# A change to a kernel

A Trainium2 kernel in Tile. Each change is traced through the code before it is run; then its result is given, and at the end why.

## The inputs

From the reference program:

~~~python
D_MODEL = 1024
BATCH = 1
SEQ = 1024
DEPTH = 2
GRID_W = 64
N_HEADS = 16
N_KV_HEADS = 4
HEAD_DIM = D_MODEL // N_HEADS
GROUP = N_HEADS // N_KV_HEADS
Q_BLOCK = 128
ROPE_THETA = 10000.0
ATTN_QKV = N_HEADS * HEAD_DIM + 2 * N_KV_HEADS * HEAD_DIM
GLA_HEADS = 4
GLA_DK = D_MODEL // 2 // GLA_HEADS
GLA_DV = D_MODEL // GLA_HEADS
GLA_QK = GLA_HEADS * GLA_DK
GLA_V = GLA_HEADS * GLA_DV
GATE_RANK = 16
GATE_TAU = 16.0
GLA_CHUNK = 64
GLA_IN = 2 * GLA_QK + 2 * GLA_V + 2 * GATE_RANK
D_FF = 4 * D_MODEL
N_MIXERS = 2
N_ATTN = (DEPTH + 1) // 2
N_GLA = DEPTH // 2
EPS = 1e-6
kernel_name = 'hybrid_gqa_axialrope_bigla_sqrelu'
_drawn_inputs = setup_inputs
def setup_inputs(seed: int = 0) -> dict:
    key = jax.random.key(seed)
    ks = jax.random.split(key, 16)
    nrm = lambda k, shape, fan_in: jax.random.normal(k, shape, jnp.float32) * (fan_in ** -0.5)
    gain = lambda k, shape: 1.0 + 0.05 * jax.random.normal(k, shape, jnp.float32)
    return {
        'x': jax.random.normal(ks[0], (BATCH, SEQ, D_MODEL), jnp.float32),
        'norm_mix': gain(ks[1], (DEPTH, D_MODEL)),
        'norm_mlp': gain(ks[2], (DEPTH, D_MODEL)),
        'attn_w_qkv': nrm(ks[3], (N_ATTN, D_MODEL, ATTN_QKV), D_MODEL),
        'attn_q_norm': gain(ks[4], (N_ATTN, HEAD_DIM)),
        'attn_k_norm': gain(ks[5], (N_ATTN, HEAD_DIM)),
        'attn_w_o': nrm(ks[6], (N_ATTN, N_HEADS * HEAD_DIM, D_MODEL), N_HEADS * HEAD_DIM),
        'gla_w_in': nrm(ks[7], (N_GLA, D_MODEL, GLA_IN), D_MODEL),
        'gla_w_gate_up': nrm(ks[8], (N_GLA, 2, GATE_RANK, GLA_QK), GATE_RANK),
        'gla_b_gate': 0.1 * jax.random.normal(ks[9], (N_GLA, 2, GLA_QK), jnp.float32),
        'gla_out_norm': gain(ks[10], (N_GLA, GLA_DV)),
        'gla_w_o': nrm(ks[11], (N_GLA, GLA_V, D_MODEL), GLA_V),
        'mlp_w_in': nrm(ks[12], (DEPTH, D_MODEL, D_FF), D_MODEL),
        'mlp_w_out': nrm(ks[13], (DEPTH, D_FF, D_MODEL), D_FF),
        'final_norm': gain(ks[14], (D_MODEL,)),
    }
def setup_inputs(seed=0):
    import zlib
    import numpy as np
    out = dict(_drawn_inputs(seed))
    spreads = {}
    factors = {'attn_q_norm': 8.0, 'attn_k_norm': 8.0, 'gla_b_gate': 3.001, 'gla_out_norm': 2.938}
    for name, (base, spread) in spreads.items():
        noise = np.random.default_rng([zlib.crc32(name.encode()), seed]).standard_normal(out[name].shape)
        drawn = base * np.exp(spread * noise) if base else spread * noise
        out[name] = __import__('jax').numpy.asarray(drawn.astype(out[name].dtype))
    for name, factor in factors.items():
        out[name] = (out[name] * factor).astype(out[name].dtype)
    return out
~~~

## The kernel

This version passes the check below. Parts that the changes do not touch are left out, as marked.

~~~python
from contextlib import ExitStack
from functools import partial
from types import SimpleNamespace
import concourse.bass as bass
import concourse.tile as tile
from concourse import mybir
from concourse.masks import make_identity
F32 = mybir.dt.float32
F32R = mybir.dt.float32r
AF = mybir.ActivationFunctionType
ALU = mybir.AluOpType
AX = mybir.AxisListType
PSUM = bass.MemoryType.PSUM
DRAM = bass.MemoryType.DRAM
P = 128
D = 1024
S = 1024
KT = D // P
HN = S // 2
HALF = (slice(0, HN), slice(HN, S))
EPS = 1e-6
FF = 4096
NFT = FF // P
NPAIR = NFT // 2
# ... lines 25 to 30 stand in the diff
    def pool_of(stack, name, bufs=1, side=None):
        return stack.enter_context(tc.tile_pool(name=name, bufs=bufs, side=side, reuse_waits="tile"))
# ... lines 33 to 38 stand in the diff
        dram = top.enter_context(tc.tile_pool(name="dram", bufs=1, space=DRAM))
        nc.scalar.preload_act_table_set("natural_log_exp_and_others")
        colt = const.tile([P, NCOL], F32, name="colt")
        nc.sync.dma_start(out=colt, in_=cols)
        gneg = const.tile([P, NCOL], F32, name="gneg")
        nc.vector.tensor_scalar_mul(gneg, colt, -0.5)
        ident = const.tile([P, P], F32, name="ident")
        make_identity(nc, ident)
        ones_f = const.tile([P, P], F32, name="ones_f")
        nc.vector.memset(ones_f, 1.0)
        ones = const.tile([P, P], F32R, name="ones")
        nc.scalar.copy(out=ones, in_=ones_f)
# ... lines 51 to 56 stand in the diff
            nc.scalar.copy(out=hi, in_=src)
            (leng or nc.vector).tensor_tensor(out=lo, in0=src, in1=hi.bitcast(F32), op=ALU.subtract)
        def load_w(src, pool=None, tag="w", n=D):
            raw = env.raw.tile([P, D], F32, tag="raw", name="raw")
            nc.sync.dma_start(out=raw[:, :n], in_=src)
            pl = pool or wpool
            wh = pl.tile([P, D], F32R, tag=tag + "h", name=tag + "h")
            wl = pl.tile([P, D], F32R, tag=tag + "l", name=tag + "l")
            split(wh[:, :n], wl[:, :n], raw[:, :n])
            return wh, wl
# ... lines 67 to 70 left out
        def proj(tag, w, x, half):
            ps = bank(tag)
            for k in range(KT):
                ks = slice(k * P, k * P + P)
                mm3(ps, w[0][:, ks], w[1][:, ks], x[0][k][half], x[1][k][half], k == 0, k == KT - 1)
            return ps
        def halves(n):
            return [[None, None] for _ in range(n)]
        def newton(x, n, out=None):
            w = x.shape[-1]
            r0 = env.tmp.tile([P, HN], F32, tag="rs_r", name="rs_r")[:, :w]
            nc.scalar.activation(out=r0, in_=x, func=AF.Ln, bias=epst, scale=1.0 / n)
            nc.scalar.activation(out=r0, in_=r0, func=AF.Exp, scale=-0.5)
            t = env.tmp.tile([P, HN], F32, tag="rs_t", name="rs_t")[:, :w]
# ... lines 85 to 89 left out
        class SumSquares:
            def __init__(self, eng):
                self.eng, self.acc = eng, None
            def add(self, part, sq=None):
                sq = sq or env.tmp.tile([P, HN], F32, tag="sq", name="sq", bufs=2)[:, : part.shape[-1]]
                nc.scalar.activation(out=sq, in_=part, func=AF.Square)
                if self.acc is not None:
                    self.eng.tensor_tensor(out=sq, in0=self.acc, in1=sq, op=ALU.add)
                self.acc = sq
            def parts(self, ah=None, al=None):
                ah = ah or env.tmp.tile([P, HN], F32R, tag="sqh", name="sqh")
                al = al or env.tmp.tile([P, HN], F32R, tag="sql", name="sql")
                split(ah, al, self.acc)
                self.acc = ah, al
            def total(self, mat, tag="c"):
                if not isinstance(self.acc, tuple):
                    self.parts()
                ps = bank(tag)
                nc.tensor.matmul(ps, mat, self.acc[0], start=True, stop=False)
                nc.tensor.matmul(ps, mat, self.acc[1], start=False, stop=True)
                return ps
            def rms(self, n, out=None):
                return newton(self.total(ones), n, out)
        def gain_split(h, g, xh, xl, k, half, sums=None):
            xh[k][half] = big.tile([P, HN], F32R, tag="hi", name="xh")
            xl[k][half] = big.tile([P, HN], F32R, tag="lo", name="xl")
            gk = colt[:, g + k : g + k + 1]
            nc.scalar.activation(out=xh[k][half], in_=h, func=AF.Copy, scale=gk)
            if sums:
                sums.add(h)
            nc.vector.scalar_tensor_tensor(out=xl[k][half], in0=h, scalar=gk, in1=xh[k][half].bitcast(F32), op0=ALU.mult, op1=ALU.subtract)
        def by_token(r, half, rt):
            ps = bank("c")
            for i in range(4):
                nc.tensor.transpose(ps[:, i * P : i * P + P], r[:, i * P : i * P + P], ident)
            nc.scalar.activation(out=rt[:, half * 4 : half * 4 + 4], in_=ps.rearrange("p (a b) -> p a b", b=P)[:, :, 0], func=AF.Copy, scale=-0.5)
# ... lines 126 to 132 stand in the diff
            xh, xl, xr = halves(KT), halves(KT), halves(KT)
            rx = pool.tile([P, 2, HN], F32, name="rx")
            rx2 = pool.tile([P, 2, HN], F32, name="rx2")
            rt = const.tile([P, NCH], F32, name="rt")
            xstack = at.enter_context(ExitStack())
            xpool = pool_of(xstack, "xpool", 16)
            wk = [load_w(wqk[8])]
            for half in range(2):
                for k in range(KT):
                    xr[k][half] = xpool.tile([P, HN], F32, tag="xr", name="xr")
                    nc.sync.dma_start(out=xr[k][half], in_=xT[k][:, HALF[half]])
                if half == 0:
                    wk.append(load_w(wqk[9]))
# ... lines 146 to 149 left out
            xsums = [SumSquares(nc.vector) for _ in range(2)]
            wq = [load_w(wqk[i]) for i in range(2)]
            def x_squares(half):
                for k in range(KT):
                    xsums[half].add(xr[k][half], xr[k][half])
                xsums[half].parts(*[pool.tile([P, HN], F32R, tag=f"qo{2 * half + i}", name="xsq") for i in range(2)])
            tabs = pool.tile([P, 2, S], F32, name="tabs")
            nc.sync.dma_start(out=tabs, in_=rope[:, : 2 * S].rearrange("p (a b) -> p a b", a=2))
            def x_norm(half):
                xsums[half].rms(D, rx[:, half])
# ... lines 160 to 164 left out
            xstack.close()
# ... lines 166 to 168 left out
            def load_v(i):
                wvv.append(load_w(wv[i]))
            hooks += [lambda: None] * 3 + [partial(load_v, i) for i in range(2)]
            apool = pool_of(right, "apool", side="right")
            va = apool.tile([P, NCH, 2, 3, 64], F32R, name="va")
            vb = apool.tile([P, NCH, 2, 3, 64], F32R, name="vb")
            kp = pool_of(right, "kp", 2, side="right")
            qps = [pool_of(right, "qp", 1, side="right")]
            sp = pool_of(right, "sp", 2, side="right")
            kst, q1, q2, mx = {}, {}, {}, {}
            def load_k(g):
                a = kp.tile([P, S], F32R, tag="k1", name="k1")
                b = kp.tile([65, S], F32R, tag="k2", name="k2")
                rows = slice(g * 32, g * 32 + 32)
# ... lines 183 to 188 left out
            def load_q(h):
# ... lines 190 to 192 left out
                src, rows = q_dram[h // 4], slice((h % 4) * 32, (h % 4) * 32 + 32)
                for i in range(4):
                    nc.sync.dma_start(out=a[i * 32 : i * 32 + 32].bitcast(F32), in_=src[i % 2, rows])
# ... lines 196 to 213 left out
            blk_f = pool.tile([P, HN], F32, tag="t2", name="blk_f")[:, :P]
            nc.sync.dma_start(out=blk_f, in_=rope[:, 2 * S :])
            nc.scalar.copy(out=blk, in_=blk_f)
            def qk_tile(t, w=None):
                w = w or [load_w(wqk[2 * t]), load_w(wqk[2 * t + 1])]
                ga, gb = (C_KA, C_KB) if t == 4 else (C_QA, C_QB)
                for half in range(2):
# ... lines 221 to 224 left out
                    sums = SumSquares(nc.vector)
# ... lines 226 to 238 left out
            def products(half, a, b):
                cc, ss = tabs[:, 0, HALF[half]], tabs[:, 1, HALF[half]]
                out = []
                for i, (u, v, op) in enumerate(((a, b, ALU.subtract), (b, a, ALU.add))):
                    t1 = pool.tile([P, HN], F32, tag=f"t1{i}", name="t1", bufs=2)
                    t2 = pool.tile([P, HN], F32, tag="t2", name="t2")
# ... lines 245 to 249 left out
            def rotate(t, half, sums, ab, out):
                sl = HALF[half]
# ... lines 252 to 279 left out
                    vft = env.tmp.tile([P, HN], F32, tag="sq", name="vf", bufs=2)
# ... lines 281 to 296 left out
            oh, ol = halves(KT), halves(KT)
# ... lines 298 to 300 left out
            def scores(h, half, c):
                g, cs, sl = h // 4, slice(c * P, c * P + P), HALF[half]
                ps = bank("a")
                nc.tensor.matmul(ps, kst[g][0][:, cs], q1[h][:, sl], start=True, stop=False)
                nc.tensor.matmul(ps, kst[g][1][:, cs], q2[h][:, sl], start=False, stop=True)
                p = pp.tile([P, HN], F32, tag="p", name="p", bufs=3)
                phh = pp.tile([P, HN], F32R, tag="ph", name="ph")
# ... lines 308 to 314 left out
                (nc.vector if c % 2 == 0 else nc.gpsimd).tensor_tensor(out=pll, in0=p, in1=phh.bitcast(F32), op=ALU.subtract)
                queue.append((h, half, c, phh, pll))
            def values():
                h, half, c, phh, pll = queue.pop(0)
                g = h // 4
                if c == 0:
                    out_bank[0] = bank("c")
                po = out_bank[0]
                two = slice(g % 2, g % 2 + 2)
# ... lines 324 to 327 left out
                if h % 2 == 0:
                    oh[h // 2][half] = big.tile([P, HN], F32R, tag="hi", name="oh")
                    ol[h // 2][half] = big.tile([P, HN], F32R, tag="lo", name="ol")
                dst_h, dst_l = oh[h // 2][half], ol[h // 2][half]
                r0 = env.tmp.tile([P, HN], F32, tag="rs_r", name="r0")
                tt = env.tmp.tile([P, HN], F32, tag="rs_t", name="tt")
                top_, bot = slice(0, 64), slice(64, P)
# ... lines 335 to 342 left out
                src = r0
                if rows != orow:
                    nc.scalar.copy(out=tt[rows], in_=r0[orow])
                    src = tt
                nc.vector.tensor_tensor(out=dst_l[rows], in0=src[rows], in1=dst_h[rows].bitcast(F32), op=ALU.subtract)
            out_bank = [None]
            unit = 16
            for step in range(256):
                h = step // 16
                scores(h, step // 8 % 2, step % 8)
                while unit < min(256, step + LEAD):
# ... lines 354 to 356 left out
                            load_k(n // 4)
                        load_q(n)
                    max_step(n, i)
                    if i == 15:
                        max_end(n)
# ... lines 362 to 367 stand in the diff
        h_dram = dram.tile([KT, P, S], F32, name="h_dram")
        def mm_into(ps, parts, start):
            for i, (wh, wl, xh, xl) in enumerate(parts):
                nc.tensor.matmul(ps, wh, xh, start=start and i == 0, stop=False, skip_group_check=not start)
# ... lines 372 to 395 stand in the diff
                split(wh, wl, src)
                return wh, wl
        def relu_sq(t, src):
            nc.scalar.activation(out=t, in_=src, func=AF.Relu)
            nc.scalar.activation(out=t, in_=t, func=AF.Square)
        B11, B21, B22, T1, T2, T3, T4 = range(7)
        RIGHT = {"P1": B11, "P2": B21, "P3": B22, "P4": T4, "P5": T1, "P6": T2, "P7": T3}
        def mlp_in(win, x, hx, hid, hid_dram):
            blocks = win.rearrange("(j i a) p (b n) -> j a b p i n", i=2, a=2, b=2)
            ngr = NPAIR // 2
# ... lines 406 to 414 stand in the diff
                pl = hx if g < 2 and nm == "s1" else hid
                return pl.tile([P, HN], F32, tag="hx", name=nm)
            def run(g, p):
                wh, wl = factors.pop((g, p))
                xs = x[RIGHT[p]]
                if p == "P1":
                    alpha[g] = [bank("a") for _ in range(2)]
                if p in ("P2", "P5"):
                    beta[g] = [bank("b") for _ in range(2)]
                for i in range(2):
                    ps = (alpha if p in ("P1", "P6", "P7", "P4") else beta)[g][i]
                    parts = []
                    for k in range(4):
                        ks = slice(i * HN + k * P, i * HN + k * P + P)
                        parts.append((wh[:, ks], wl[:, ks], xs[0][k], xs[1][k]))
                    mm_into(ps, parts, p in ("P1", "P2", "P5"))
                    t = tiles.setdefault((g, i), {})
                    if p in ("P1", "P6", "P5"):
                        nm = {"P1": "s1", "P6": "s2", "P5": "s5"}[p]
                        t[nm] = tile_of(g, nm)
                        nc.scalar.copy(out=t[nm], in_=ps)
                    elif p in ("P2", "P7", "P3"):
                        c = t[{"P2": "s1", "P7": "s5", "P3": "s2"}[p]]
                        nc.vector.tensor_tensor(out=c, in0=ps, in1=c, op=ALU.add)
                        relu_sq(c, c)
                        if p == "P2":
                            store(g, i, B11, c)
                        elif p == "P7":
                            store(g, i, B22, c)
                        else:
                            h11, h22 = t["s1"], t["s5"]
                            t1 = tile_of(g, "t1")
                            nc.vector.tensor_tensor(out=t1, in0=c, in1=h11, op=ALU.subtract)
                            store(g, i, T1, t1)
                            t["t2"] = t2 = tile_of(g, "t2")
                            nc.vector.tensor_tensor(out=t2, in0=h22, in1=t1, op=ALU.subtract)
                            store(g, i, T2, t2)
                            nc.vector.tensor_tensor(out=c, in0=h22, in1=c, op=ALU.subtract)
                            store(g, i, T3, c)
                    else:
                        c = tile_of(g, "h21")
                        relu_sq(c, ps)
                        store(g, i, B21, c)
# ... lines 458 to 471 stand in the diff
                        weights[g, sub] = Weights(partial(lambda j, r, c: blocks[j, c, r], 2 * g + sub), raw2 if sub else env.raw)
            def load(g, p, sub):
                loads[g, p, sub] = t = hst.tile([P, 2, HN], F32, tag="hst", name="hst")
                j = 4 * g + 2 * sub
                nc.sync.dma_start(out=t, in_=hid_dram[RIGHT[p], j : j + 2].rearrange("i p n -> p i n"))
            def prep(g, p, sub):
                t = loads.pop((g, p, sub))
                w = weights[g, sub].factor(p)
                xs = []
                for i in range(2):
                    hi = big.tile([P, HN], F32R, tag="hi", name="hh")
                    lo = big.tile([P, HN], F32R, tag="lo", name="hl")
                    split(hi, lo, t[:, i])
                    xs.append((hi, lo))
                factors[g, p, sub] = w, xs
            def parts(f, m, sl=slice(0, HN)):
                (wh, wl), xs = f
                out = []
                for i in range(2):
                    ms = slice(i * HN + m * P, i * HN + m * P + P)
                    out.append((wh[:, ms], wl[:, ms], xs[i][0][:, sl], xs[i][1][:, sl]))
                return out
            DST = {"P1": (0, 0), "P2": (0, 0), "P6": (0, 1), "P7": (4, 1), "P4": (4, 0), "P5": (4, 1), "P3": (0, 1)}
            LAST = {"P2": 0, "P4": 0, "P5": 1, "P3": 1}
            def run(g, p, sub):
                if p == "P1" and sub == 0:
                    alpha[g] = [bank("a") for _ in range(4)]
                if p in ("P2", "P5") and sub == 0:
                    beta[g] = [bank("b" if m < 2 else "c") for m in range(4)]
                chain = (alpha if p in ("P1", "P6", "P7", "P4") else beta)[g]
                start = p in ("P1", "P2", "P5")
                row, half = DST[p]
# ... lines 504 to 509 stand in the diff
                        return
                    for q in range(2):
# ... lines 512 to 522 stand in the diff
                            done(row + m, half)
            steps = [(g, p, sub) for g in range(ngr) for p in ("P1", "P2", "P6", "P7", "P4", "P5", "P3") for sub in range(2)]
            return steps, begin, load, prep, run
        class Finish:
            quarters = True
            def __init__(self, ht, pool):
# ... lines 529 to 534 stand in the diff
                per = HN // n
                for k0 in range(0, KT, per):
                    y = self.pool.tile([P, HN], F32, tag="y", name="y", bufs=2)
                    for i in range(per):
                        k = k0 + i
                        h = self.ht[k][half][:, sl]
                        if eng is nc.vector:
                            eng.scalar_tensor_tensor(out=y[:, i * n : i * n + n], in0=h, scalar=gneg[:, C_FIN + k : C_FIN + k + 1], in1=ro, op0=ALU.mult, op1=ALU.mult)
                            continue
                        nc.scalar.activation(out=h, in_=h, func=AF.Copy, scale=gneg[:, C_FIN + k : C_FIN + k + 1])
                        eng.tensor_tensor(out=y[:, i * n : i * n + n], in0=h, in1=ro, op=ALU.mult)
                    o = slice(half * HN + sl.start, half * HN + sl.stop)
                    nc.sync.dma_start(out=yT[k0 : k0 + per, :, o].rearrange("a p n -> p a n"), in_=y.rearrange("p (a n) -> p a n", a=per))
            def square(self, m, half, sl):
                sq = self.pool.tile([P, HN // 2], F32, tag="s2", name="sq", bufs=5)
                nc.scalar.activation(out=sq, in_=self.ht[m][half][:, sl], func=AF.Square)
                return sq
            def __call__(self, m, half, sl=None):
# ... lines 553 to 559 stand in the diff
                        s = slice(q * 256, q * 256 + 256)
                        sq = self.square(m, 1, s)
                        if m > 4:
                            nc.gpsimd.tensor_tensor(out=sq, in0=self.seg[q], in1=sq, op=ALU.add)
                        self.seg[q] = sq
                    return
                q = sl.start // 256
                sq = self.square(m, 1, sl)
                if m < 3:
# ... lines 569 to 578 stand in the diff
                self.ht = ht
# ... lines 580 to 596 stand in the diff
                    hp = pool_of(mid, "hp", side="right")
                    scratch = mid.enter_context(ExitStack())
                    env.tmp = pool_of(scratch, "tmpr", side="right")
                    big2 = pool_of(one, "big2", 8)
                    ht = halves(KT)
                    x = [([None] * 4, [None] * 4) for _ in range(7)]
                    r = [None, None]
                    def xsplit(what, k, t, pool):
                        x[what][0][k] = pool.tile([P, HN], F32R, tag="hi", name="xh")
                        x[what][1][k] = pool.tile([P, HN], F32R, tag="lo", name="xl")
                        split(x[what][0][k], x[what][1][k], t)
                    def mid_norm(half, sums):
                        r[half] = sums.rms(D, wpool.tile([P, HN], F32, tag="ro", name="rm", bufs=2))
                    def normed(k, half):
                        t = ht[k][half]
# ... lines 612 to 627 stand in the diff
                            nc.sync.dma_start(out=hm_dram[m][:, HALF[half]], in_=h)
                            for _ in range(2):
# ... lines 630 to 681 stand in the diff
                    for m in range(KT):
                        ht[m][half] = hp.tile([P, HN], F32, name=f"h{m}_{half}")
                done = Finish(ht, pool_of(ph, "fin", side="right")) if last else Next(ht)
                steps, begin, load, prep, run = mlp_out(wout, hid_dram, ht, raw2, hst, done)
                begin(0)
                for st in steps[:2]:
                    load(*st)
                for row, half in ((0, 0), (0, 1), (4, 1), (4, 0)):
                    for m in range(row, row + 4):
                        nc.sync.dma_start(out=ht[m][half], in_=hm_dram[m][:, HALF[half]])
                prep(*steps[0])
                for n, st in enumerate(steps):
                    if n + 2 < len(steps):
                        load(*steps[n + 2])
                    if n + 1 < len(steps):
                        prep(*steps[n + 1])
                    if st[1:] == ("P6", 0):
                        begin(st[0] + 1)
                    run(*st)
# ... lines 701 to 711 stand in the diff
            cm = gc.tile([P, 2 * P], F32, name="cm")
            nc.sync.dma_start(out=cm, in_=cmat)
            mask = cm[:, :P].bitcast(mybir.dt.uint32)
            diag = cm[:, P:]
            zt = gc.tile([98, S], F32R, name="zt")
            rt = gc.tile([P, NCH], F32, name="rt")
            nc.scalar.activation(out=zt[96:98].rearrange("p (a b) -> p a b", b=P), in_=ones_f[96:98, None].to_broadcast([2, NCH, P]), func=AF.Copy)
            def log_sigmoid(ps, out=None):
# ... lines 720 to 725 left out
                nc.vector.scalar_tensor_tensor(out=o, in0=four(ps), scalar=0.0, in1=four(e), op0=ALU.min, op1=ALU.subtract)
                return o
            def in_proj(hd, late=None):
                first = hd == 0
                graw = g2.tile([98, 256], F32, tag="graw", name="graw", bufs=1)
                gt = g2.tile([98, 256], F32R, tag="gt", name="gt", bufs=1)
# ... lines 732 to 734 left out
                nc.vector.tensor_tensor(out=gt[64:98], in0=graw[64:98], in1=gt[64:98].bitcast(F32), op=ALU.subtract)
                kt = g2.tile([P, S], F32, tag="kt", name="kt")
                qt = g2.tile([P, S], F32, tag="qt", name="qt", bufs=1)
                def feat(t, w, half, scale):
                    ps = proj("a" if first else "b", w, x, half)
                    if norms and t is qt:
                        norms.pop(0)()
                    nc.vector.scalar_tensor_tensor(
                        out=t[:, HALF[half]], in0=ps, scalar=-0.5 * scale, in1=rg[half], op0=ALU.mult, op1=ALU.mult)
                wq = load_w(gqk[2 * hd]) if first else None
                wk = load_w(gqk[2 * hd + 1])
# ... lines 746 to 753 left out
                def logits(d, half):
                    ps = bank("c")
                    nc.tensor.matmul(ps, gt[:, d * P : d * P + P], zt[:, HALF[half]], start=True, stop=True)
                    c4 = slice(half * 4, half * 4 + 4)
                    log_sigmoid(ps, lg[:, d, c4, 1:])
                    for c in range(half * 4, half * 4 + 4):
                        nc.vector.tensor_tensor_scan(out=lg[:, d, c, 1:], data0=ones_f, data1=lg[:, d, c, 1:], initial=0.0, op0=ALU.mult, op1=ALU.add)
# ... lines 761 to 764 left out
                    nc.vector.tensor_tensor(out=ex[:, :, c4, 2], in0=lg[:, :, c4, P], in1=lg[:, :, c4, 64], op=ALU.subtract)
# ... lines 766 to 769 left out
                def low_rank(c, z):
                    cs = slice(c * P, c * P + P)
                    pt = bank("c")
# ... lines 773 to 827 left out
            def sweep_back(qt, kt, lg, v):
# ... lines 829 to 845 left out
                def weights(c):
# ... lines 847 to 877 left out
            def gate_out(hd, half, sr, po):
                sl = HALF[half]
                sums = SumSquares(nc.vector)
                for e in range(2):
                    sums.add(po[e])
                r = sums.rms(256)
                for e in range(2):
                    y = env.tmp.tile([P, HN], F32, tag="sq", name="y", bufs=2)
                    nc.vector.scalar_tensor_tensor(out=y, in0=po[e], scalar=gneg[:, C_OUT + e : C_OUT + e + 1], in1=r, op0=ALU.mult, op1=ALU.mult)
                    nc.vector.tensor_tensor(out=y, in0=y, in1=sr[e][:, sl], op=ALU.mult)
                    if hd == 3:
                        k = 2 * hd + e
                        gh[k][half] = big.tile([P, HN], F32R, tag="hi", name="og")
                        gl[k][half] = big.tile([P, HN], F32R, tag="lo", name="og")
                        split(gh[k][half], gl[k][half], y)
                        continue
                    yh = env.tmp.tile([P, HN], F32R, tag="sqh", name="yh")
                    yl = env.tmp.tile([P, HN], F32R, tag="sql", name="yl")
                    split(yh, yl, y)
                    nc.sync.dma_start(out=og_dram[0, 2 * hd + e, :, sl], in_=yh.bitcast(F32))
                    nc.sync.dma_start(out=og_dram[1, 2 * hd + e, :, sl], in_=yl.bitcast(F32))
            def sweep_out(hd, v, sr, qe, am, sb_, kf, ex):
                late, state, sfs = None, [None], {}
                def states(c):
                    st = state[0]
                    if c < NCH - 1:
                        pk = bank("c")
# ... lines 905 to 915 left out
                for half in range(2):
                    po = [bank("a") for _ in range(2)]
                    for ci in range(4):
# ... lines 919 to 923 left out
                        for e in range(2):
                            es = slice(e * P, e * P + P)
# ... lines 926 to 934 left out
            late = None
            gh, gl = halves(KT), halves(KT)
            for hd in range(4):
                qt, kt, lg, v = cur
# ... lines 939 to 944 stand in the diff
                                dst[k][half] = big.tile([P, HN], F32R, tag=tag, name="og")
                                nc.sync.dma_start(out=dst[k][half].bitcast(F32), in_=og_dram[i, k, :, HALF[half]])
                late = sweep_out(hd, v, sr, *core)
# ... lines 948 to 955 stand in the diff
    g = lambda n: np.asarray(inp[n])
    def tiles(w):
        m = w.shape[1] // P
        return f(w.reshape(KT, P, m, P).transpose(2, 1, 0, 3).reshape(m, P, D))
    def moving(w):
        return f(w.reshape(2, 4, P, 256).transpose(0, 2, 1, 3).reshape(2, P, D))
    out = {"xT": f(g("x")[0].T.reshape(KT, P, S))}
# ... lines 963 to 966 left out
    for t in range(4):
        for part in (0, 16):
            cq.append(np.concatenate([(4 * t + j) * 64 + dim + part for j in range(4)]))
    for part in (0, 16):
        cq.append(np.concatenate([1024 + j * 64 + dim + part for j in range(4)]))
    out["wqk"] = tiles(w[:, np.concatenate(cq)])
    out["wv"] = moving(w[:, 1280:])
    out["wo"] = tiles(g("attn_w_o")[0])
    out["win0"] = tiles(g("mlp_w_in")[0])
    out["wout0"] = f(g("mlp_w_out")[0].reshape(NFT, P, D))
# ... lines 977 to 990 left out
    out["gwo"] = tiles(g("gla_w_o")[0])
    out["win1"] = tiles(g("mlp_w_in")[1])
    out["wout1"] = f(g("mlp_w_out")[1].reshape(NFT, P, D))
    cols = np.zeros((P, NCOL), np.float32)
    for c, v in ((C_MIX0, g("norm_mix")[0]), (C_MLP0, g("norm_mlp")[0]), (C_MIX1, g("norm_mix")[1]),
                 (C_MLP1, g("norm_mlp")[1]), (C_FIN, g("final_norm")), (C_OUT, g("gla_out_norm")[0])):
# ... lines 997 to 1005 left out
    blk = np.kron(np.eye(4), np.ones((32, 32)))
# ... lines 1007 to 1011 left out
_OUT = (KT, P, S)
def kernel(**inputs):
# ... lines 1014 to 1020 left out
    for name, a in _layout(inputs).items():
        arrays[f"in_{name}_dram"] = a
        args.append(nc.dram_tensor(f"in_{name}_dram", a.shape, _mybir.dt.from_np(a.dtype), kind="ExternalInput").ap())
    args.append(nc.dram_tensor("out_dram", _OUT, F32, kind="ExternalOutput").ap())
# ... lines 1025 to 1028 left out
~~~

## The check

Each version is built for the chip and then run in the instruction-level simulator with its race detector on. The run must end, and the outputs must be finite and agree with the reference within bounds. A version can fail by a data race, a semaphore race, a deadlock, NaN or inf, wrong values, a read of memory that it has not written, or a refusal by the build. The simulator fills memory that was never written with NaN and refuses most reads of bytes that still belong to an earlier tile. Tile gives a tile its slot at its first write; tiles of one tag take their slots in the order in which the code first writes them, while other ready work may be reordered; a deadlock over slots is found when the kernel is built.

## Change 1, to the kernel above

~~~diff
--- before.py
+++ after.py
@@ -25,6 +25,7 @@
 NCH = S // P
 LEAD = 22
 LAG = 3
+LATER = 150
 C_MIX0, C_MLP0, C_MIX1, C_MLP1, C_FIN, C_QA, C_QB, C_KA, C_KB, C_OUT, NCOL = 0, 8, 16, 24, 32, 40, 41, 42, 43, 44, 46
 def trunk_kernel(tc, xT, wqk, wv, wo, win0, wout0, gqk, gv, gvz, gr, gate, gwo, win1, wout1, cols, rope, cmat, yT):
     nc = tc.nc
@@ -33,6 +34,7 @@
     with ExitStack() as top:
         const = pool_of(top, "const")
         env = SimpleNamespace()
+        wraw = pool_of(top, "wraw", 2)
         wpool = pool_of(top, "wpool", 3)
         big = pool_of(top, "big", 16)
         psum = top.enter_context(tc.tile_pool(name="psum", bufs=1, space=PSUM))
@@ -51,6 +53,12 @@
         epst = const.tile([P, 1], F32, name="epst")
         nc.vector.memset(epst, EPS)
         PS_BUFS = {"a": 4, "b": 2, "c": 2}
+        class Turns:
+            def __init__(self, *pools):
+                self.order, self.n = [p for p, k in pools for _ in range(k)], 0
+            def tile(self, *a, **k):
+                self.n += 1
+                return self.order[(self.n - 1) % len(self.order)].tile(*a, **k)
         def bank(tag):
             return psum.tile([P, HN], F32, tag=tag, name="ps_" + tag, bufs=PS_BUFS[tag])
         def split(hi, lo, src, leng=None):
@@ -126,7 +134,7 @@
         kv_dram = dram.tile([4, P, S], F32, name="kv_dram")
         q_dram = [dram.tile([4, P, S], F32, name=f"q_dram{t}") for t in range(4)]
         with ExitStack() as at:
-            env.raw, env.tmp = pool_of(at, "wraw", 2), pool_of(at, "tmp")
+            env.raw, env.tmp = wraw, pool_of(at, "tmp")
             right = at.enter_context(ExitStack())
             ph0 = at.enter_context(ExitStack())
             pool = pool_of(ph0, "ph0")
@@ -362,6 +370,9 @@
                     unit += 1
                 if len(queue) > LAG:
                     values()
+                if step == 200:
+                    ahead = [load_w(wo[m]) for m in range(3)]
+            begun = [proj("b", ahead[m], (oh, ol), 0) for m in range(2)]
             while queue:
                 values()
             right.close()
@@ -372,24 +383,29 @@
                 nc.tensor.matmul(ps, wh, xl, start=False, stop=False, skip_group_check=not start)
                 nc.tensor.matmul(ps, wl, xh, start=False, stop=i == len(parts) - 1, skip_group_check=not start)
         class Weights:
-            def __init__(self, block, pool):
+            def __init__(self, block, pool, order=("11", "12", "21", "22")):
                 self.block, self.pool = block, pool
                 self.raw = {}
-                for rc in ("11", "12", "21", "22"):
-                    self.load(rc)
-            def load(self, rc):
-                self.raw[rc] = t = self.pool.tile([P, D], F32, tag="raw", name="raw")
-                nc.sync.dma_start(out=t.rearrange("p (i n) -> p i n", i=2), in_=self.block(int(rc[0]) - 1, int(rc[1]) - 1))
-            def factor(self, p):
-                raw = self.raw
-                if p == "P6":
+                self.load(*order)
+            def load(self, *order):
+                for rc in order:
+                    self.raw[rc] = t = self.pool.tile([P, D], F32, tag="raw", name="raw")
+                    nc.sync.dma_start(out=t.rearrange("p (i n) -> p i n", i=2), in_=self.block(int(rc[0]) - 1, int(rc[1]) - 1))
+            def combine(self, reload=True):
+                if "S1" not in self.raw:
+                    raw = self.raw
                     a11, a12, a21, a22 = (raw.pop(k) for k in ("11", "12", "21", "22"))
                     nc.vector.tensor_tensor(out=a22, in0=a21, in1=a22, op=ALU.add)
                     nc.vector.tensor_tensor(out=a21, in0=a11, in1=a21, op=ALU.subtract)
                     nc.vector.tensor_tensor(out=a11, in0=a22, in1=a11, op=ALU.subtract)
                     nc.vector.tensor_tensor(out=a12, in0=a12, in1=a11, op=ALU.subtract)
                     raw.update(S1=a22, S2=a11, S3=a21, S4=a12)
-                    self.load("22")
+                    if reload:
+                        self.load("22")
+            def factor(self, p):
+                raw = self.raw
+                if p not in ("P1", "P2"):
+                    self.combine()
                 src = raw[{"P1": "11", "P2": "12", "P3": "S4", "P4": "22", "P5": "S1", "P6": "S2", "P7": "S3"}[p]]
                 wh = wpool.tile([P, D], F32R, tag="wh", name="wh")
                 wl = wpool.tile([P, D], F32R, tag="wl", name="wl")
@@ -406,9 +422,15 @@
             weights, factors, alpha, beta, tiles = {}, {}, {}, {}, {}
             def begin(g):
                 if g < ngr:
-                    weights[g] = Weights(lambda r, c: blocks[g, r, c], env.raw)
+                    weights[g] = Weights(lambda r, c: blocks[g, r, c], env.raw, ("11", "12") if g == 1 else ("22", "11", "21", "12"))
             def prep(g, p):
                 factors[g, p] = weights[g].factor(p)
+            def combine():
+                weights[0].combine(False)
+                begin(1)
+            def reload():
+                weights[0].load("22")
+                weights[1].load("22", "21")
             def store(g, i, what, t):
                 nc.sync.dma_start(out=hid_dram[what, 2 * g + i], in_=t)
             def tile_of(g, nm):
@@ -458,14 +480,15 @@
                         t4 = tile_of(g, "t4")
                         nc.vector.tensor_tensor(out=t4, in0=c, in1=t["t2"], op=ALU.subtract)
                         store(g, i, T4, t4)
-            rest = ("P6", "P5", "P7", "P3", "P4")
+            rest = ("P5", "P6", "P7", "P3", "P4")
             steps = [(g, p) for g in (0, 1) for p in ("P1", "P2")] + [(g, p) for g in (0, 1) for p in rest]
             steps += [(g, p) for g in range(2, ngr) for p in ("P1", "P2") + rest]
-            return steps, begin, prep, run
+            return steps, begin, prep, run, combine, reload
         def mlp_out(wout, hid_dram, ht, raw2, hst, done):
             blocks = wout.rearrange("(j i a) p (b n) -> j a b p i n", i=2, a=2, b=2)
             ngr = NPAIR // 4
             weights, factors, alpha, beta, loads = {}, {}, {}, {}, {}
+            ends = done.ends
             def begin(g):
                 if g < ngr:
                     for sub in range(2):
@@ -504,6 +527,9 @@
                 def drain(m, sl=slice(0, HN)):
                     h = ht[row + m][half][:, sl]
                     nc.vector.tensor_tensor(out=h, in0=chain[m][:, sl], in1=h, op=ALU.add)
+                def close():
+                    while ends:
+                        ends.pop(0)()
                 f = factors[g, p, sub]
                 if g == ngr - 1 and p == "P3" and done.quarters:
                     if sub == 0:
@@ -512,11 +538,15 @@
                         sl = slice(q * 256, q * 256 + 256)
                         for m in range(4):
                             mm_into(chain[m][:, sl], parts(factors[g, p, 0], m, sl) + parts(f, m, sl), False)
+                            if m == 1:
+                                close()
                             drain(m, sl)
                             done(m, half, sl)
+                    close()
                     return
                 for m in range(4):
                     mm_into(chain[m], parts(f, m), start and sub == 0)
+                    close()
                     if sub:
                         drain(m)
                         if g == ngr - 1 and p in LAST:
@@ -529,6 +559,7 @@
                 self.ht, self.pool, self.late = ht, pool, None
                 self.sums = SumSquares(nc.gpsimd)
                 self.seg = {}
+                self.ends = []
             def norm(self, half, sl, ps, eng):
                 n = sl.stop - sl.start
                 ro = newton(ps, D, wpool.tile([P, HN], F32, tag="ro", name="ro", bufs=2)[:, :n])
@@ -553,7 +584,8 @@
                 if half == 0:
                     self.sums.add(self.ht[m][0])
                     if m == KT - 1:
-                        self.norm(0, slice(0, HN), self.sums.total(ones, "a"), nc.gpsimd)
+                        self.sums.parts()
+                        self.ends.append(lambda: self.norm(0, slice(0, HN), self.sums.total(ones, "a"), nc.gpsimd))
                     return
                 if m >= 4:
                     for q in range(2):
@@ -569,10 +601,12 @@
                     nc.vector.tensor_tensor(out=sq, in0=self.seg[q], in1=sq, op=ALU.add)
                     self.seg[q] = sq
                     return
-                ps = bank("a")[:, :256]
-                nc.tensor.matmul(ps, ones_f, self.seg[q], start=True, stop=False)
-                nc.tensor.matmul(ps, ones_f, sq, start=False, stop=True)
-                self.norm(1, sl, ps, nc.vector)
+                def end():
+                    ps = bank("a")[:, :256]
+                    nc.tensor.matmul(ps, ones_f, self.seg[q], start=True, stop=False)
+                    nc.tensor.matmul(ps, ones_f, sq, start=False, stop=True)
+                    self.norm(1, sl, ps, nc.vector)
+                self.ends.append(end)
         class Next:
             quarters = False
             def __init__(self, ht):
@@ -580,17 +614,18 @@
                 self.x = halves(KT), halves(KT)
                 self.sums = [SumSquares(nc.gpsimd) for _ in range(2)]
                 self.ro = [None, None]
+                self.ends = []
             def __call__(self, m, half, sl=None):
                 h = self.ht[m][half]
                 gain_split(h, C_MIX1, *self.x, m, half, self.sums[half])
                 nc.sync.dma_start(out=h_dram[m][:, HALF[half]], in_=h)
             def norm_of(self, half):
                 self.ro[half] = self.sums[half].rms(D, wpool.tile([P, HN], F32, tag="ro", name="ro", bufs=2))
-        def layer_rest(w, src, o, gcol, win, wout, last):
+        def layer_rest(w, src, o, gcol, win, wout, last, ahead, begun):
             hid_dram = dram.tile([7, NPAIR, P, HN], F32, name=f"hid_dram{last}")
             hm_dram = dram.tile([KT, P, S], F32, name=f"hm_dram{last}")
             with ExitStack() as ph:
-                env.raw = pool_of(ph, "mraw", 6)
+                env.raw = Turns((wraw, 2), (pool_of(ph, "mraw", 4), 4))
                 with ExitStack() as one:
                     hx = pool_of(one, "hx", 4, side="right")
                     mid = one.enter_context(ExitStack())
@@ -612,16 +647,22 @@
                         nc.vector.scalar_tensor_tensor(out=t, in0=t, scalar=gneg[:, gcol + k : gcol + k + 1], in1=r[half], op0=ALU.mult, op1=ALU.mult)
                         return t
                     todo = []
+                    hid_pool = []
+                    steps, begin, prep, run, combine, reload = mlp_in(win, x, hx, SimpleNamespace(tile=lambda *a, **k: hid_pool[0].tile(*a, **k)), hid_dram)
+                    weights_ahead = iter(steps)
                     for half in range(2):
                         sums = SumSquares(nc.vector if half else nc.gpsimd)
                         for m in range(KT):
                             if half and m == 2:
                                 mid_norm(0, first)
                                 todo = list(range(KT))
-                            wm = load_w(w[m])
+                            if ahead:
+                                wm = ahead.pop(0)
+                            else:
+                                wm = load_w(w[m])
                             xr = hx.tile([P, HN], F32, tag="hx", name="xr")
                             nc.sync.dma_start(out=xr, in_=src[m][:, HALF[half]])
-                            ps = proj("b" if m % 4 == 0 else "a", wm, o, half)
+                            ps = begun.pop(0) if begun else proj("b" if m % 4 == 0 else "a", wm, o, half)
                             h = ht[m][half] = hp.tile([P, HN], F32, name=f"h{m}_{half}")
                             nc.vector.tensor_tensor(out=h, in0=ps, in1=xr, op=ALU.add)
                             sums.add(h)
@@ -630,52 +671,56 @@
                                 if todo:
                                     k = todo.pop(0)
                                     xsplit(B11 if k < 4 else B21, k % 4, normed(k, 0), big2)
+                            if half and m == 5:
+                                ahead = [load_w(w[i]) for i in (6, 7)]
+                                begin(0)
+                            if half and m == 6:
+                                prep(*next(weights_ahead))
+                                prep(*next(weights_ahead))
+                                combine()
                         first = sums
-                    hid_pool = []
-                    steps, begin, prep, run = mlp_in(win, x, hx, SimpleNamespace(tile=lambda *a, **k: hid_pool[0].tile(*a, **k)), hid_dram)
-                    begin(0)
-                    weights_ahead = iter(steps)
-                    prep(*next(weights_ahead))
-                    prep(*next(weights_ahead))
                     mid_norm(1, first)
                     ramp = iter(steps)
-                    begin(1)
                     for _ in range(2):
                         run(*next(ramp))
-                    for k in range(4):
-                        b11, b21, b12, b22 = ht[k][0], ht[4 + k][0], normed(k, 1), normed(4 + k, 1)
-                        nc.vector.tensor_tensor(out=b11, in0=b12, in1=b11, op=ALU.subtract)
-                        t2 = env.tmp.tile([P, HN], F32, tag="sq", name="t2", bufs=2)
-                        nc.vector.tensor_tensor(out=t2, in0=b22, in1=b11, op=ALU.subtract)
-                        xsplit(T2, k, t2, big)
-                        nc.vector.tensor_tensor(out=b21, in0=b21, in1=t2, op=ALU.subtract)
                     for _ in range(2):
                         prep(*next(weights_ahead))
+                    for k in range(4):
+                        normed(k, 1)
+                        nc.vector.tensor_tensor(out=ht[k][0], in0=ht[k][1], in1=ht[k][0], op=ALU.subtract)
+                        xsplit(T1, k, ht[k][0], big)
+                    for _ in range(2):
                         run(*next(ramp))
+                    prep(*next(weights_ahead))
+                    reload()
                     for k in range(4):
-                        xsplit(T1, k, ht[k][0], big)
-                    for k in range(4):
-                        nc.vector.tensor_tensor(out=ht[k][1], in0=ht[4 + k][1], in1=ht[k][1], op=ALU.subtract)
-                        xsplit(T3, k, ht[k][1], big)
-                    for k in range(4):
-                        xsplit(B22, k, ht[4 + k][1], big)
-                    scratch.close()
-                    big3 = pool_of(one, "big3", 4)
-                    for k in range(4):
-                        xsplit(T4, k, ht[4 + k][0], big3)
+                        t2 = env.tmp.tile([P, HN], F32, tag="sq", name="t2", bufs=2)
+                        nc.vector.tensor_tensor(out=t2, in0=normed(4 + k, 1), in1=ht[k][0], op=ALU.subtract)
+                        xsplit(T2, k, t2, big)
+                        nc.gpsimd.tensor_tensor(out=ht[4 + k][0], in0=ht[4 + k][0], in1=t2, op=ALU.subtract)
+                    prep(*next(weights_ahead))
+                    with tc.high_priority(offset=-LATER):
+                        for k in range(4):
+                            nc.gpsimd.tensor_tensor(out=ht[k][1], in0=ht[4 + k][1], in1=ht[k][1], op=ALU.subtract)
+                            xsplit(T3, k, ht[k][1], big)
+                        for k in range(4):
+                            xsplit(B22, k, ht[4 + k][1], big)
+                        scratch.close()
+                        big3 = pool_of(one, "big3", 4)
+                        for k in range(4):
+                            xsplit(T4, k, ht[4 + k][0], big3)
                     mid.close()
                     hid_pool.append(pool_of(one, "hid", 16, side="right"))
-                    prep(*next(weights_ahead))
                     for g, p in ramp:
-                        ahead = next(weights_ahead, None)
-                        if ahead:
-                            prep(*ahead)
-                        if p == "P6":
+                        nxt = next(weights_ahead, None)
+                        if nxt:
+                            prep(*nxt)
+                        if p == "P5":
                             begin(g + 1) if g else None
                         run(g, p)
                 env.tmp = pool_of(ph, "tmp2", side="right")
+                raw2 = pool_of(ph, "raw2", 6)
                 hst = pool_of(ph, "hst", 3)
-                raw2 = pool_of(ph, "raw2", 6)
                 hp = pool_of(ph, "hacc", side="right")
                 ht = halves(KT)
                 for half in range(2):
@@ -701,11 +746,11 @@
                 if last:
                     return
                 return done.x, done.ro, [partial(done.norm_of, half) for half in range(2)]
-        x, rg, norms = layer_rest(wo, xT, (oh, ol), C_MLP0, win0, wout0, False)
+        x, rg, norms = layer_rest(wo, xT, (oh, ol), C_MLP0, win0, wout0, False, ahead, begun)
         og_dram = dram.tile([2, KT, P, S], F32, name="og_dram")
         with ExitStack() as ph:
             xh, xl = x
-            env.raw, env.tmp = pool_of(ph, "wraw", 2), pool_of(ph, "tmp")
+            env.raw, env.tmp = wraw, pool_of(ph, "tmp")
             g1 = pool_of(ph, "g1")
             gc = pool_of(ph, "gc")
             g2 = pool_of(ph, "g2", 2)
@@ -939,6 +984,7 @@
                 core = sweep_back(qt, kt, lg, v)
                 sr = silu_r(hd)
                 if hd == 3:
+                    ahead = [load_w(gwo[m]) for m in range(3)]
                     for half in range(2):
                         for k in range(6):
                             for i, dst, tag in ((0, gh, "hi"), (1, gl, "lo")):
@@ -948,8 +994,9 @@
                 if hd + 1 < 4:
                     cur = in_proj(hd + 1, late)
                 else:
+                    begun = [proj("b", ahead[m], (gh, gl), 0) for m in range(2)]
                     late()
-        layer_rest(gwo, h_dram, (gh, gl), C_MLP1, win1, wout1, True)
+        layer_rest(gwo, h_dram, (gh, gl), C_MLP1, win1, wout1, True, ahead, begun)
 def _layout(inp):
     import numpy as np
     f = lambda a: np.ascontiguousarray(np.asarray(a, dtype=np.float32))
~~~

### Trace

1. The hunks, in order.
- `LATER = 150`; `wraw` (2 slots of [P, D]) becomes a top-level pool; `Turns` hands `tile()` calls round several pools.
- Attention: `env.raw = wraw`; at step 200 three `load_w(wo[m])`; after the loop two `proj("b", ...)` before the queue drains.
- `Weights`: load order is an argument; `combine` is split out of P6; `factor` combines for anything but P1 and P2.
- `mlp_in`: new load orders, `combine`, `reload`; `rest` starts with P5.
- `mlp_out`: `close()` runs postponed `ends`; `Finish` postpones its norms.
- `layer_rest`: Turns(wraw 2, mraw 4), early weight loads, right operands rebuilt in a new order, some at lowered priority; `raw2` and `hst` swap.
- GLA: `env.raw = wraw`, three `gwo` tiles ahead, two projections before `late()`.

2. Attention projections. `proj` half 0 reads `oh[0..7][0]`. Is `oh[7][0]` written? `h = step // 16`, half is `step // 8 % 2`, so head 15 half 0 is steps 240 to 247. With LAG 3, the queue after step 255 holds 253, 254, 255, all half 1. Step 247 was consumed by `values()` at step 250. Both 64-row parts exist.

3. Banks there. Remaining `values()` calls use the open `out_bank`, tag "c"; scores use "a". The two "b" banks stay held until the additions in `layer_rest`. The score-max work has `unit` at 256 by step 234, so no later allocation comes from it. `wpool` has 3 "wh" slots, filled by wo 0, 1, 2; no printed line loads a weight between step 200 and the end. `ahead.pop(0)` at m=0, 1, 2 matches `begun` at m=0, 1 and `proj` at m=2. At m=4 the third "b" bank waits only for m=0's addition. Closed.

4. `wpool` at the end of the output projection. At half 1, m=5 the slots hold w5, then w6 and w7. After m=6, P1 takes w5's slot, P2 takes w6's; w7 stays for m=7. `(1,P1)` is prepared after two runs and takes w7's slot, `(1,P2)` that of `(0,P1)`, and P5 that of `(0,P2)`. Every holder's reader is traced earlier. No cycle.

5. Raw slots, the main suspicion: can the split of six slots into 2 + 4 deadlock? `load_w` calls through Turns: half 0 m=3..7 is 5, half 1 m=0..5 is 6, w6 and w7 are 2, making indices 0..12. Positions 0, 1 are wraw, 2..5 mraw.
- begin(0): "22" is 13 → pos 1 wraw; "11" 14, "21" 15, "12" 16 → mraw.
- combine(False) makes S1=13, S2=14, S3=15, S4=16 in place, after P1 and P2 were split from "11" and "12".
- begin(1): "11" 17 → mraw (fourth), "12" 18 → wraw; index 12, w7's raw, is freed by its split.
- reload: g0 "22" 19 → wraw, where S1 is free since `(0,P5)` was prepared just before. g1 "22" 20 → mraw waits for S2, read by the P6 prep; "21" 21 waits for S3, read by the P7 prep.
Neither prep needs indices 20 or 21, so both waits end.

6. Later trips. In trip `(0,P3)` the prep is `(1,P5)`: combine needs 17, 18, 20, 21, all loaded; its reload 22 → mraw takes S4 of g0, read by the `(0,P3)` prep. At `(1,P5)`, begin(2) takes 23 mraw, 24 wraw (free since `(0,P4)`), 25 wraw (waits for g1's S4, read by `(1,P3)`'s prep), 26 mraw. From then on each group takes five consecutive positions mod 6, so at most 2 fall in wraw and at most 4 in mraw: a group never exhausts its own pool. The previous group's tiles are all released by its own preps, which precede the new group's. The last group follows the same rule.

7. `mlp_out` uses P6, P7, P4, P5, P3, so "22" is needed before S1 and S4 are freed. Could its reload be stuck behind them? The five tiles are at five distinct positions, so the argument of step 6 covers it. `raw2` has six plain slots.

8. Does `factor` find every key? g0: P1 "11", P2 "12", S1..S4 after combine, "22" from `reload`. g1: "21" and "22" come from `reload` before `(1,P5)`. `src = raw[...]` does not pop, so "S1" keeps combine from repeating.

9. P5 before P6. P5 starts beta and copies to s5; P6 adds to alpha (P1+P6) and copies to s2; P7 reads s5, P3 adds to beta and reads s2. All producers precede. P5 takes two "b" banks freed by P2's additions; alpha holds four "a" for g 0 and 1. s5 goes to `hid`, appended before the ramp loop.

10. Right operands. B12 is normed once, T1 = B12 - B11 into `ht[k][0]`; B22 is normed once, T2 = B22 - T1, T4 = B21 - T2, T3 = B22 - B12. The signs match the removed lines. The new GpSimd subtractions have SBUF operands only, which suits the Trainium skill's GPSIMD page (no PSUM access). `big` "hi" gets T1, T2, T3, B22: 16 tiles, in slots of finished `o` tiles. Does lower priority cause a cycle? T4 needs `big3` and the closed `tmpr`; `hid` needs `hp` released by T3, B22 and T4. None of these needs `wpool` or raw tiles, so no loop forms. The handling of a negative offset is not printed.

11. `Finish`, half 0. At P4 sub 1, m=3, `parts()` is issued and a closure appended. It runs in P5 sub 0 after m=0. `total` finds a tuple and takes bank "a"; the alpha banks were last read by P4's drains, beta holds b, b, c, c. The skill's PSUM page warns that a `first_mm` clears the bits of its whole bank; this sum has its own bank, so beta's bits survive. In-place scaling touches `ht[k][0]`, while P5 and P3 add to half 1.

12. `Finish`, half 1. At q=0, m=3 `end` is appended and runs at q=1, m=1. `end` reads `self.seg[0]`; only `seg[1]` changes meanwhile. "s2" tiles live: seg[0], the q0 sq, old seg[1], and the new q1 m=0 sq: 4 of 5. The last `close()` runs the q=1 norm, so all of yT is written. `ends` is one list object, mutated in place; `Next` leaves it empty.

13. GLA end. `proj` half 0 needs `gh[6..7][0]` from `gate_out(3, 0)`. `sweep_out` returns a postponed piece, presumably half 1; the deciding lines are left out. `gate_out` itself uses bank "c", so the held "b" banks do not block it. Tiles k<6 are loaded before. The three `ahead` weights meet no later printed `load_w`.

14. Space: wraw was 8 KiB in the attention and GLA phases already, and in `layer_rest` mraw shrinks by exactly 2 slots. `raw2` and `hst` only swap, so no total grows.

15. No fault was found. The riskiest access is `reload()` into split pools; it is closed by `prep(*next(weights_ahead))` for P5 just before it, which frees S1, and by the P6 and P7 preps, which do not depend on it. What remains open is the unseen body of `sweep_out` and the negative priority offset. The forecast is a pass.

Verdict before the run: it passes the check (chance of passing: 80 in 100).

### Result

The version passed the check. It also gave the right result on a Trainium2 chip.

## Why change 1 passed

A near version deadlocked:

~~~text
DeadlockException: Deadlock detected!
Tile raw_6794 (needed by I-6795, InstDMACopy from kernel.py::393) is waiting for a slot of tag 'raw' (without tag= or offset=, a tile's tag is its name) of pool 'wraw' (bufs=2); all of that tag's slots are held by raw_6733, raw_6735.
Tile raw_6798 (needed by I-6799, InstDMACopy from kernel.py::393) is waiting for a slot of tag 'raw' (without tag= or offset=, a tile's tag is its name) of pool 'mraw' (bufs=4); all of that tag's slots are held by raw_6731, raw_6737, raw_6790, raw_6792.
If the tiles on a line above must be live at the same time, raise bufs= for their tag or give some of them another tag.
[cut]
~~~

From that version to this one:

~~~diff
--- before.py
+++ after.py
@@ -429,4 +429,5 @@
                 weights[0].combine(False)
                 begin(1)
+            def reload():
                 weights[0].load("22")
                 weights[1].load("22", "21")
@@ -483,5 +484,5 @@
             steps = [(g, p) for g in (0, 1) for p in ("P1", "P2")] + [(g, p) for g in (0, 1) for p in rest]
             steps += [(g, p) for g in range(2, ngr) for p in ("P1", "P2") + rest]
-            return steps, begin, prep, run, combine
+            return steps, begin, prep, run, combine, reload
         def mlp_out(wout, hid_dram, ht, raw2, hst, done):
             blocks = wout.rearrange("(j i a) p (b n) -> j a b p i n", i=2, a=2, b=2)
@@ -648,5 +649,5 @@
                     todo = []
                     hid_pool = []
-                    steps, begin, prep, run, combine = mlp_in(win, x, hx, SimpleNamespace(tile=lambda *a, **k: hid_pool[0].tile(*a, **k)), hid_dram)
+                    steps, begin, prep, run, combine, reload = mlp_in(win, x, hx, SimpleNamespace(tile=lambda *a, **k: hid_pool[0].tile(*a, **k)), hid_dram)
                     weights_ahead = iter(steps)
                     for half in range(2):
@@ -672,4 +673,5 @@
                                     xsplit(B11 if k < 4 else B21, k % 4, normed(k, 0), big2)
                             if half and m == 5:
+                                ahead = [load_w(w[i]) for i in (6, 7)]
                                 begin(0)
                             if half and m == 6:
@@ -691,4 +693,5 @@
                         run(*next(ramp))
                     prep(*next(weights_ahead))
+                    reload()
                     for k in range(4):
                         t2 = env.tmp.tile([P, HN], F32, tag="sq", name="t2", bufs=2)
~~~

The riskiest place is the raw weight slots, now dealt out by `Turns` over `wraw` (2) and `mraw` (4). After the in-place `combine`, group 0's four tiles stay live as S1 to S4 until the P5, P6, P7 and P3 preps read them.

The near version called `weights[0].load("22")` and `weights[1].load("22", "21")` inside `combine()`, and loaded w7 only afterwards. Counting the turns, raw_6733 and raw_6735 are likely group 0's "11" and "21" (S2, S3), raw_6731 and raw_6737 its "22" and "12" (S1, S4), and raw_6790 and raw_6792 group 1's "11" and "12". The reload raw_6794 then waits for S2 or S3, and raw_6798 for S1 or S4. Behind raw_6798 in `mraw` stood w7's raw tile. The preps that free those slots take their "wh" slots after w7's, and tiles of one tag are first written in code order, so the wait closes on itself.

Here `ahead = [load_w(w[i]) for i in (6, 7)]` puts w7 ahead of `begin(0)`, and `reload()` follows the P5 prep that frees S1. Its other two tiles wait only for the P6 and P7 preps, which need neither. The deciding rule, first writes in code order within a tag, is Tile's stated rule; the message confirms the held slots.

The trace in hindsight. The forecast was right. Steps 4 to 6 decided it: with w6 and w7 at indices 11 and 12, group 0 takes 13 to 16, group 1's first two take 17 and 18, and `reload()` takes 19 to 21; the recount agrees. Step 15 credits only `reload()` and its neighbouring preps; loading w7 before `begin(0)` was counted in steps 4 and 5 but not named as a guard. Step 13 presumed the postponed half from the left-out body of `sweep_out`, and step 10 left the negative priority offset open; the passing build and simulator run settle both for the check, and the correct chip result supports them there.

To carry over. When loads are moved earlier into tile pools shared in turn, list the tiles still live in each pool at each new load, and check that no prep that frees a slot must come after a tile queued behind that load, in any tag it uses.
